# A change to a kernel

A Trainium2 kernel in raw Bass. Each change is traced through the code before it is run; then its result is given, and at the end why.

## The inputs

From the reference program:

~~~python
D_MODEL = 1024
BATCH = 1
SEQ = 1024
DEPTH = 1
DSA_HEADS = D_MODEL // 128
DSA_HEAD_DIM = 64
DSA_LATENT = D_MODEL // 8
IDX_HEADS = 4
IDX_DIM = 32
TOPK_MAX = 256
DIFF_HEADS = D_MODEL // 256
DIFF_QK_DIM = 64
DIFF_V_DIM = 2 * DIFF_QK_DIM
DSA_OUT = DSA_HEADS * DSA_HEAD_DIM
DIFF_OUT = DIFF_HEADS * DIFF_V_DIM
MIX_WIDTH = DSA_OUT + DIFF_OUT
IN_SPLITS = (DSA_HEADS * DSA_HEAD_DIM,
             DSA_LATENT,
             IDX_HEADS * IDX_DIM,
             IDX_DIM,
             IDX_HEADS,
             DIFF_HEADS * 2 * DIFF_QK_DIM,
             DIFF_HEADS * 2 * DIFF_QK_DIM,
             DIFF_HEADS * DIFF_V_DIM)
IN_WIDTH = sum(IN_SPLITS)
Q_BLOCK = 128
N_GROUPS = 4
EXPERTS_PER_GROUP = 8
N_EXPERTS = N_GROUPS * EXPERTS_PER_GROUP
EXPERT_TOPK = 2
D_EXPERT = D_MODEL // 4
EPS = 1e-6
kernel_name = "hybrid_dsa_diffattn_hmoe_block"
_drawn_inputs = setup_inputs
def setup_inputs(seed: int = 0) -> dict:
    key = jax.random.key(seed)
    ks = jax.random.split(key, 26)
    f32 = jnp.float32
    D = D_MODEL
    def nrm(k, shape, std):
        return jax.random.normal(k, shape, f32) * std
    def gain(k, shape):
        return 1.0 + 0.05 * jax.random.normal(k, shape, f32)
    return {
        "x": nrm(ks[0], (BATCH, SEQ, D), 1.0),
        "c": nrm(ks[1], (BATCH, D), 1.0),
        "w_ada": nrm(ks[2], (DEPTH, D, 6 * D), 0.5 * D ** -0.5),
        "b_ada": nrm(ks[3], (DEPTH, 6 * D), 0.02),
        "g_attn": gain(ks[4], (DEPTH, D)),
        "w_in": nrm(ks[5], (DEPTH, D, IN_WIDTH), D ** -0.5),
        "g_kv": gain(ks[6], (DEPTH, DSA_LATENT)),
        "w_uk": nrm(ks[7], (DEPTH, DSA_HEADS, DSA_LATENT, DSA_HEAD_DIM), DSA_LATENT ** -0.5),
        "w_uv": nrm(ks[8], (DEPTH, DSA_HEADS, DSA_LATENT, DSA_HEAD_DIM), DSA_LATENT ** -0.5),
        "lam_q1": nrm(ks[9], (DEPTH, DIFF_QK_DIM), 0.1),
        "lam_k1": nrm(ks[10], (DEPTH, DIFF_QK_DIM), 0.1),
        "lam_q2": nrm(ks[11], (DEPTH, DIFF_QK_DIM), 0.1),
        "lam_k2": nrm(ks[12], (DEPTH, DIFF_QK_DIM), 0.1),
        "g_sub": gain(ks[13], (DEPTH, DIFF_V_DIM)),
        "w_out": nrm(ks[14], (DEPTH, MIX_WIDTH, D), MIX_WIDTH ** -0.5),
        "g_moe": gain(ks[15], (DEPTH, D)),
        "w_group": nrm(ks[16], (DEPTH, D, N_GROUPS), D ** -0.5),
        "b_group": nrm(ks[17], (DEPTH, N_GROUPS), 0.01),
        "w_router": nrm(ks[18], (DEPTH, D, N_EXPERTS), D ** -0.5),
        "b_router": nrm(ks[19], (DEPTH, N_EXPERTS), 0.01),
        "w_gate": nrm(ks[20], (DEPTH, N_EXPERTS, D, D_EXPERT), D ** -0.5),
        "w_up": nrm(ks[21], (DEPTH, N_EXPERTS, D, D_EXPERT), D ** -0.5),
        "w_down": nrm(ks[22], (DEPTH, N_EXPERTS, D_EXPERT, D), D_EXPERT ** -0.5),
        "g_final": gain(ks[23], (D,)),
    }
def setup_inputs(seed=0):
    import zlib
    import numpy as np
    out = dict(_drawn_inputs(seed))
    spreads = {}
    factors = {'g_kv': 7.386,
     'lam_q1': 8.0,
     'lam_k1': 8.0,
     'lam_k2': 43.744,
     'g_sub': 5.134,
     'g_moe': 3.457,
     'b_group': 8.0,
     'b_router': 8.0,
     'lam_q2': 8.0}
    for name, (base, spread) in spreads.items():
        noise = np.random.default_rng([zlib.crc32(name.encode()), seed]).standard_normal(out[name].shape)
        drawn = base * np.exp(spread * noise) if base else spread * noise
        out[name] = __import__('jax').numpy.asarray(drawn.astype(out[name].dtype))
    for name, factor in factors.items():
        out[name] = (out[name] * factor).astype(out[name].dtype)
    return out
~~~

## The kernel

This version passes the check below. Parts that the changes do not touch are left out, as marked.

~~~python
import math
from contextlib import ExitStack
import concourse.bass as bass
from concourse import mybir
F32 = mybir.dt.float32
I32 = mybir.dt.int32
U32 = mybir.dt.uint32
ALU = mybir.AluOpType
ACT = mybir.ActivationFunctionType
AX_X = mybir.AxisListType.X
P = 128
BANK = 512
def tile_at(i):
    return ("diff", "dsa")[i // 32], i // 8 % 4, 7 - i % 8
def groups_of(i):
    kind, _, t = tile_at(i)
    step = 4 if kind == "diff" else 2
    return [(b, min(b + step, t + 1)) for b in range(0, t + 1, step)]
def behind(p):
    return 3 + 9 * p // 5
def on_dve(g):
    return g % 3 == 2
def hybrid_layer(nc, x, c, w_ada, b_ada, g_attn, w_in, g_kv, w_uk, w_uv, lam_q1, lam_k1, lam_q2, lam_k2,
                 g_sub, w_out, g_moe, w_group, b_group, w_router, b_router, w_gate, w_up, w_down, g_final, out):
    _, S, D = x.shape
    T = S // P
    KC = D // P
    _, NH, LAT, DH = w_uk.shape
    DV = g_sub.shape[1]
    QD = lam_q1.shape[1]
    NG = w_group.shape[2]
    NE = w_router.shape[2]
    EPG = NE // NG
    NR = NG + NE
    DE = w_gate.shape[3]
    IH = 4
    ID = 32
    OFF_LAT = NH * DH
    OFF_FQ = OFF_LAT + LAT + IH * ID + ID + IH
    NIDX = OFF_FQ - OFF_LAT
    DIFF = (w_in.shape[2] - OFF_FQ) // 3
    NDIFF = DIFF // DV
    TOPK = min(256, S // 4)
    T0 = TOPK // P
    EPS = 1e-6
    LAM0 = 0.8 - 0.6 * math.exp(0.0)
    NEG = -1e30
    LOW = -3.0e38
    FIXED = 4
    WIDE = 10
    PAIRS = (NE - FIXED - WIDE) // 2
    EXTRA = 3
    RING = 5
    NOV = 21
    BODY = FIXED + WIDE + PAIRS
    NSTEP = BODY + EXTRA
    NT = BODY + NOV
    MODC = 2 * KC
    NROW = 6 * D // BANK - 4
    HALVES = 2 * (3 * DIFF + NH * DH) // P
    KV = NH + T
    UNITS = 4
    NA = 2 * UNITS * T
    GROUPS = [0]
    for i in range(NA):
        GROUPS.append(GROUPS[-1] + len(groups_of(i)))
    assert HALVES == 32 and KV == 16 and D == 1024 and S == 1024 and DH == 64 and QD == 64 and DV == 128 and LAT == 128
    wide = iter(range(FIXED, FIXED + WIDE))
# ... lines 69 to 73 left out
    first_w, at = [], 0
# ... lines 75 to 80 left out
    sel_tiles = list(range(T0, T))
    sc_off, at = {}, 0
# ... lines 83 to 85 left out
    SCW = at
    NS = len(sel_tiles)
    ONACT = 2
    ONDVE = NS - ONACT
    h2_dram = nc.dram_tensor("h2_rows", [S, D], F32, kind="Internal").ap()
    mod_dram = nc.dram_tensor("modulation_row", [1, NROW * BANK], F32, kind="Internal").ap()
    y_dram = nc.dram_tensor("expert_rows", [NT * P, D], F32, kind="Internal").ap()
    ctx = ExitStack()
    with ctx:
        def sb(name, shape, dt=F32):
            return ctx.enter_context(nc.sbuf_tensor(name, shape, dt))
        def sem(name):
            return ctx.enter_context(nc.semaphore(name))
        class Chain:
            def __init__(self, eng, s):
                self.eng, self.s, self.base, self.n = eng, s, 0, 0
            def __call__(self, ins):
                ins.then_inc(self.s, 1)
                self.n += 1
                self.eng.wait_ge(self.s, self.base + self.n)
            def loop(self, u, per):
                self.start = self.n if isinstance(self.base, int) and self.base == 0 else self.start
                self.base, self.n, self.per = self.start + u * per, 0, per
            def leave(self, times, late=0):
                assert self.n == self.per - late, (self.n, self.per, late)
                self.n, self.base = self.start + times * self.per - late, 0
        HT = sb("HT", [P, KC, S])
        QKV = sb("QKV", [P, 6 * 4096])
        X = sb("X", [P, 8192])
        SC = sb("SC", [P, SCW])
        BIAS = sb("BIAS", [P, 3, S])
        R = sb("R", [P, S])
        ident = sb("ident", [P, P])
        ones = sb("ones", [P, P])
        before = sb("before", [P, P])
# ... lines 121 to 157 left out
        PS = ctx.enter_context(nc.psum_tensor("PS", [P, 8, BANK], F32))
# ... lines 159 to 161 left out
        WI = QKV[:, 4 * 4096:4 * 4096 + KC * NIDX].rearrange("p (j n) -> p j n", j=KC)
        brow = QKV[0:1, 18720:18720 + 2 * BANK].rearrange("p (a n) -> p a n", a=2)
        mrow = [QKV[0:1, a:a + BANK] for a in (22560, 23072, 23584, 19744)]
        WIK = QKV[:, 5 * 4096:5 * 4096 + KC * P].rearrange("p (j n) -> p j n", j=KC)
        WD = QKV[:, 5 * 4096 + 1024:5 * 4096 + 1024 + KC * (LAT + IH)].rearrange("p (j n) -> p j n", j=KC)
        XT = X[:, :].rearrange("p (t d) -> p t d", t=T)
        iqT = X[:, 0:S]
        ikT = X[:, S:2 * S]
        ckvT, ckv = X[:, 0:S], X[:, 2 * S:3 * S]
        RL = X[:, 3 * S:5 * S].rearrange("p (a n) -> p a n", a=2)
        WS = X[:, 5 * S:7 * S].rearrange("p (a j n) -> p a j n", a=2, j=KC)
        zero_rows = X[:, 7 * S:8 * S]
# ... lines 174 to 177 left out
        HF = HT[:, :, :].rearrange("p k n -> p (k n)")
        sc_buf = [X[:, 2 * S * n:2 * S * (n + 1)].rearrange("p (m n) -> p m n", m=2) for n in range(3)]
        PT = X[:, 6 * S:8 * S].rearrange("p (g n) -> p g n", g=4)
# ... lines 181 to 188 left out
        def score_bank(i):
            t = tile_at(i)[2]
            return i % 2 if t < 4 else 0
        def score_banks_free(i):
            both_small = i >= 1 and tile_at(i)[2] < 4 and tile_at(i - 1)[2] < 4
            return 2 * (i - 1) if both_small else 2 * i
        def probs_ready(i):
            return i + 1 if i < NA // 2 else NA // 2 + 2 * (i + 1 - NA // 2)
        def bias_slot(i, m):
            return i // T % 2 if i < NA // 2 else (2 * (i - NA // 2) + m + 2) % 3
        sel_tmp = [[BIAS[:, i, :] for i in range(3)], [X[:, S * i:S * (i + 1)] for i in (2, 3, 4)]]
        def dist(t):
            return R[:, S - P * (t + 1):S]
        consts, pchain = sem("consts"), sem("pchain")
# ... lines 203 to 205 left out
        vec_in, acc_cols, ada_done, acc_rows, acc_pool, arow_ps, arow_sb = (
            sem(n) for n in ("vec_in", "acc_cols", "ada_done", "acc_rows", "acc_pool", "arow_ps", "arow_sb"))
        b_in, row_out = [sem(f"b_in{i}") for i in range(2)], [sem(f"row_out{i}") for i in range(4)]
# ... lines 209 to 211 left out
        wi_in, ws_in = sem("wi_in"), [sem(f"ws_in{i}") for i in range(2)]
# ... lines 213 to 217 left out
        iqk_ps, iqk_sb, lat_ps, lat_sb, lat_sq, lat_rstd, ckv_done = (
            sem(n) for n in ("iqk_ps", "iqk_sb", "lat_ps", "lat_sb", "lat_sq", "lat_rstd", "ckv_done"))
        ckvT_ps, ckvT_sb = sem("ckvT_ps"), sem("ckvT_sb")
        ix_ps, ix_relu, ix_acc, ix_mask = sem("ix_ps"), sem("ix_relu"), sem("ix_acc"), sem("ix_mask")
        kv_ps, kv_sb, pj_ps, pj_sb = sem("kv_ps"), sem("kv_sb"), sem("pj_ps"), sem("pj_sb")
# ... lines 223 to 249 left out
        WGU = [w.rearrange("p (g c n) -> p c g n", g=2, c=KC) for w in gu_at]
        WDN = [w.rearrange("p (c n) -> p c n", c=2) for w in dn_at]
# ... lines 252 to 274 left out
        win_d = w_in[0].rearrange("(j p) n -> p j n", p=P)
        def gate_up_load(sp, e, b):
            for dst, src in ((gu_at[b][:, 0:2048], wg_d), (gu_at[b][:, 2048:4096], wu_d)):
                sp.dma_start(dst, src[bass.ds(e, 1)].rearrange("o p n -> (o p) n")).then_inc(gu_in[b], 16)
        def down_load(sp, e, b):
            sp.dma_start(dn_at[b], wd_d[bass.ds(e, 1)].rearrange("o p n -> (o p) n")).then_inc(dn_in[b], 16)
        eid_done = sem("eid_done")
        passed, zero_done, fill_out = sem("passed"), sem("zero_done"), sem("fill_out")
        def settle(eng):
            eng.sem_inc(passed, 1)
        block = ctx.enter_context(nc.Block())
        @block.sync
        def _(sp):
# ... lines 288 to 291 left out
            for t in range(0, T, 2):
                sp.dma_start(XT[:, t:t + 2, :], x[0, P * t:P * (t + 2), :].rearrange("(t p) d -> p t d", p=P)
                             ).then_inc(x_in[t // 2], 16)
            sp.dma_start(WI, win_d[:, :, OFF_LAT:OFF_FQ]).then_inc(wi_in, 16)
            def ada_load(i):
                sp.dma_start(ada[i % 4], w_ada[0, :, BANK * i:BANK * (i + 1)].rearrange("(j p) n -> p j n", p=P)
                             ).then_inc(ada_in[i % 4], 16)
            def b_load(r):
                sp.dma_start(brow[:, r % 2, :], b_ada[:, BANK * (4 + r):BANK * (5 + r)]).then_inc(b_in[r % 2], 16)
            for i in range(4):
                ada_load(i)
            for r in range(2):
                b_load(r)
            for i in range(4):
                sp.wait_ge(ada_done, i + 1)
                ada_load(4 + i)
            for r in range(NROW):
                if r == 4:
                    sp.wait_ge(xt_ps, 2 * KC)
                    for i in range(2):
                        sp.dma_start(WS[:, i], win_d[:, :, P * i:P * (i + 1)]).then_inc(ws_in[i], 16)
                sp.wait_ge(arow_sb, r + 1)
                sp.dma_start(mod_dram[:, BANK * r:BANK * (r + 1)], mrow[r % 4]).then_inc(row_out[r % 4], 16)
                if r + 2 < NROW:
                    b_load(r + 2)
                if r + 4 < NROW:
                    ada_load(8 + r)
            for i in range(2, 4):
                sp.wait_ge(pj_ps, 2 * (i - 1))
                sp.dma_start(WS[:, i % 2], win_d[:, :, P * i:P * (i + 1)]).then_inc(ws_in[i % 2], 16)
            sp.wait_ge(zero_done, 1)
            for j in range(NOV - EXTRA - 12):
                sp.dma_start(y_dram[(NSTEP + j) * P:(NSTEP + j + 1) * P, :], zero_rows).then_inc(fill_out, 16)
            with sp.Fori(2, 8) as a:
                for b in range(2):
                    sp.wait_ge(pj_ps, 4 * a + 2 * b - 2)
                    sp.dma_start(WS[:, b], win_d[:, :, bass.ds(a * (2 * P) + (OFF_FQ + P * (b - 4)), P)]
                                 ).then_inc(ws_in[b], 16)
                    sp.dma_start(y_dram[bass.ds(a * (2 * P) + (BODY + NOV - 16 + b) * P, P), :], zero_rows
                                 ).then_inc(fill_out, 16)
            sp.wait_ge(qk_done, NA)
            sp.dma_start(wo, w_out[0].rearrange("(k p) n -> p k n", p=P)).then_inc(wo_in, 16)
            for i in range(4):
                sp.wait_ge(row_out[i], 4 * NROW)
            sp.wait_ge(pv_done, GROUPS[NA // 2])
            sp.dma_start(mod_rows[:, 0:D], mod_dram[:, 0:D].partition_broadcast(P).rearrange("p o n -> p (o n)")
                         ).then_inc(vec_in, 16)
            sp.wait_ge(pv_done, GROUPS[NA])
            for t in range(T):
                sp.dma_start(XT[:, t, :], x_d[t]).then_inc(x_in[min(t, 1)], 16)
                if t == 0:
                    sp.dma_start(mod_rows[:, D:4 * D], mod_dram[:, D:4 * D].partition_broadcast(P).rearrange(
# ... lines 344 to 357 left out
            def store(n, row, b):
                sp.wait_ge(y_sb, n + 1)
                sp.dma_start(y_dram[bass.ds(row, P), :], ysb[b]).then_inc(y_out[b], 16)
            def expert_of(w):
                step = max(n for n in range(NSTEP) if first_w[n] <= w)
                tile, half = order[step], w - first_w[step]
                if tile >= BODY:
                    sp.wait_ge(route_done, 2)
                    return sp.value_load(ovi[0:1, tile - BODY:tile - BODY + 1], min_val=0, max_val=NE - 1)
                r = tile if tile < FIXED + WIDE else 2 * tile - FIXED - WIDE + half
                sp.wait_ge(eid_done, 1)
                return sp.value_load(eid[0:1, r:r + 1], min_val=0, max_val=NE - 1)
            def after(step):
                return range(first_w[step] + RING, min(first_w[step + 1] + RING, first_w[NSTEP]))
            for i in range(2):
# ... lines 373 to 389 left out
            def overflow_load(j, b):
                e = sp.value_load(ovi[0:1, bass.ds(j, 1)], min_val=0, max_val=NE - 1)
                gate_up_load(sp, e, b)
                down_load(sp, e, b)
# ... lines 394 to 396 left out
            with sp.Fori(0, (NOV - EXTRA) // 2) as i:
                for b in range(2):
                    with sp.If(n_ov > 2 * i + (b + EXTRA)):
                        store(2 * i + (NSTEP + b), (2 * i + (NSTEP + b)) * P, b)
                        settle(sp)
                        with sp.If(n_ov > 2 * i + (b + EXTRA + 2)):
                            overflow_load(2 * i + (b + EXTRA + 2), b)
                        sp.wait_ge(y_out[b], i * 16 + 16 * (NSTEP // 2 + 1))
                        settle(sp)
            for b in range(2):
                sp.wait_ge(y_out[b], 16 * (NSTEP // 2))
            sp.sem_inc(rows_out, 1)
            for t in range(T):
# ... lines 410 to 413 left out
        def _(pool):
# ... lines 415 to 425 left out
            pool.iota(iota_p[:, :], pattern=[[1, P]], base=0, channel_multiplier=0,
                      allow_small_or_imprecise_dtypes=True).then_inc(consts, 1)
            pool.iota(iota_t[:, :], pattern=[[1, NT]], base=0, channel_multiplier=0,
                      allow_small_or_imprecise_dtypes=True).then_inc(consts, 1)
            pool.iota(tok[:, :], pattern=[[P, T]], base=0, channel_multiplier=1,
                      allow_small_or_imprecise_dtypes=True).then_inc(consts, 1)
            link(pool.iota(R[:, :], pattern=[[1, S]], base=P - S, channel_multiplier=-1,
                           allow_small_or_imprecise_dtypes=True))
            pool.affine_select(out=R[:, :], in_=R[:, :], compare_op=ALU.is_ge, fill=NEG, base=S - P,
                               pattern=[[-1, S]], channel_multiplier=1).then_inc(consts, 1)
            def rstd(col, n, width, scale=1.0):
                link(pool.tensor_scalar(ss[:, col:col + n], ss[:, col:col + n], 1.0 / width, EPS, ALU.mult, ALU.add))
                return pool.tensor_tensor(ss[:, col:col + n], ss[:, col:col + n], neghalf[:, 0:n], ALU.pow)
# ... lines 439 to 444 left out
            pool.tensor_copy(WD[:, :, 0:LAT], WI[:, :, 0:LAT]).then_inc(wcopy, 1)
            pool.tensor_copy(WD[:, :, LAT:LAT + IH], WI[:, :, NIDX - IH:NIDX]).then_inc(wcopy, 1)
            pool.wait_ge(xt_ps, 2 * KC)
            pool.memset(zero_rows, 0.0).then_inc(zero_done, 1)
            def chunk_sums(r):
                w = ada[r % 4]
                pool.wait_ge(ada_in[r % 4], 16 * (r // 4 + 2))
                for j in range(KC):
                    pool.tensor_scalar(w[:, j, :], w[:, j, :], cact[:, j:j + 1], 0.0, ALU.mult, ALU.add
                                       ).then_inc(pchain, 1)
                link.n += KC
                pool.wait_ge(pchain, link.n)
                for n in (4, 2):
                    link(pool.tensor_tensor(w[:, 0:n, :], w[:, 0:n, :], w[:, n:2 * n, :], ALU.add))
                pool.tensor_tensor(w[:, 0, :], w[:, 0, :], w[:, 1, :], ALU.add).then_inc(acc_pool, 1)
# ... lines 460 to 470 left out
            def diff_bias(u):
                pool.tensor_scalar(BIAS[:, u % 2, :], R[:, :], 2.0 ** (-8 * (u + 1) / NDIFF), 0.0, ALU.mult, ALU.add
                                   ).then_inc(bias_diff, 1)
            def dsa_bias(j):
                i, m = NA // 2 + j // 2, j % 2
                _, u, t = tile_at(i)
                w = P * (t + 1)
                src = SC[:, sc_off[t]:sc_off[t] + w] if t >= T0 else dist(t)
                pool.wait_ge(max_done, NA + j - 2 if j >= 2 else 2 * T * (UNITS - 1))
                pool.tensor_scalar(BIAS[:, bias_slot(i, m), 0:w], src, 2.0 ** (-8 * (2 * u + m + 1) / NH), 0.0,
                                   ALU.mult, ALU.add).then_inc(bias_dsa, 1)
            def o_scale(i):
                b = i % 2
                pool.wait_ge(o_square, i + 1)
                link(pool.tensor_scalar(oss[:, 2 + b:3 + b], oss[:, b:b + 1], 1.0 / DV, EPS, ALU.mult, ALU.add))
                pool.tensor_tensor(oss[:, 2 + b:3 + b], oss[:, 2 + b:3 + b], neghalf[:, 0:1], ALU.pow
                                   ).then_inc(o_rstd, 1)
            for i, t in enumerate(sel_tiles):
# ... lines 489 to 494 left out
                pool.tensor_tensor(sc, run, dist(t), ALU.add).then_inc(sel_done, 1)
            pool.wait_ge(sel_done, NS)
            diff_bias(0)
            diff_bias(1)
# ... lines 499 to 520 left out
            def gather(n):
                if n >= 2:
                    pool.wait_ge(t_ps, n - 1)
                pool.indirect_dma_start(out=xg[n % 2], out_offset=None, in_=h2_dram,
                                        in_offset=bass.IndirectOffsetOnAxis(
                                            ap=lst[:, order[n]:order[n] + 1].bitcast(U32), axis=0)
                                        ).then_inc(xg_in[n % 2], 16)
            def overflow_gather(n, i, b):
                pool.wait_ge(t_ps, n - 1)
                pool.tensor_copy(idx[:, b:b + 1], lst[:, bass.ds(n, 1)]).then_inc(idx_done, 1)
                pool.wait_ge(idx_done, 2 * i + (b + 1))
                settle(pool)
                pool.indirect_dma_start(out=xg[b], out_offset=None, in_=h2_dram,
                                        in_offset=bass.IndirectOffsetOnAxis(ap=idx[:, b:b + 1].bitcast(U32), axis=0)
                                        ).then_inc(xg_in[b], 16)
# ... lines 536 to 550 left out
            def fetch(t):
                for k in range(2):
                    pool.indirect_dma_start(out=yg[t % 4][k], out_offset=None, in_=y_dram,
                                            in_offset=bass.IndirectOffsetOnAxis(
                                                ap=slot[:, k, t:t + 1].bitcast(U32), axis=0)
                                            ).then_inc(yg_in[t % 4], 16)
# ... lines 557 to 565 left out
        def _(act):
# ... lines 567 to 575 left out
            act.wait_ge(cols_sb, 1)
            act.activation(cexp[:, :], cols[:, MODC:MODC + KC], ACT.Exp, scale=-1.0).then_inc(cexp_done, 1)
            for t in range(T):
                act.wait_ge(x_in[t // 2], 16)
# ... lines 580 to 587 left out
            for g in range(0, 2 * KC, 2):
                act.wait_ge(xt_ps, g + 1)
                act.activation(HT[:, g // 2, 0:BANK], PS[:, g % 4, :], ACT.Identity, bias=mod[:, g // 2:g // 2 + 1],
                               scale=sc1[:, g // 2:g // 2 + 1]).then_inc(xt_act, 1)
            act.wait_ge(lam_ready, 2)
            act.activation(lam2[:, 2:4], lam2[:, 0:2], ACT.Exp).then_inc(lam_exp, 1)
            for n in range(4):
                act.wait_ge(iqk_ps, n + 1)
                act.activation((iqT if n < 2 else ikT)[:, BANK * (n % 2):BANK * (n % 2 + 1)], PS[:, n, :], ACT.Copy
                               ).then_inc(iqk_sb, 1)
            for t in range(T):
                act.wait_ge(lat_sb, 2 * t + 2)
                if t:
                    act.wait_ge(lat_sq, t)
                act.activation(BIAS[:, 2, 0:LAT], X[:, 2 * S + LAT * t:2 * S + LAT * (t + 1)], ACT.Square,
                               accum_out=ss[:, T + t:T + t + 1]).then_inc(lat_sq, 1)
            for n in range(IH * NS):
                t = sel_tiles[n // IH]
                act.wait_ge(ix_ps, n + 1)
                if n >= 2:
                    act.wait_ge(ix_acc, n - 1)
                act.activation(RL[:, n % 2, 0:P * (t + 1)],
                               PS[:, 2 * (n % IH):2 * (n % IH) + 2, :].rearrange("p a n -> p (a n)")[:, 0:P * (t + 1)],
                               ACT.Relu, scale=ID ** -0.5).then_inc(ix_relu, 1)
            for r in range(4, NROW):
                act.wait_ge(arow_ps, r + 1)
                act.wait_ge(row_out[r % 4], 16)
                act.activation(mrow[r % 4], PS[0:1, 6 + r % 2, :], ACT.Copy).then_inc(arow_sb, 1)
            def keep_projected(p):
                if p == HALVES // 2:
                    for i in range(4):
                        act.wait_ge(row_out[i], 4 * NROW)
                at = 2 * 4096 + BANK * p
                act.wait_ge(pj_ps, p + 1)
                act.activation(QKV[:, at:at + BANK], PS[:, p % 4, :], ACT.Copy, scale=DH ** -0.5 if p < HALVES // 2 else 1.0
                               ).then_inc(pj_sb, 1)
            def keep_kv(n):
                dst = QKV[:, k_at["dsa"] + BANK * n:k_at["dsa"] + BANK * (n + 1)] if n < 2 * UNITS else vd[:, n - 2 * UNITS, :]
                act.wait_ge(kv_ps, n + 1)
                act.activation(dst, PS[:, 4 + n % 2, :], ACT.Copy).then_inc(kv_sb, 1)
            act.wait_ge(ix_acc, IH * NS)
            act.wait_ge(ix_mask, NS)
            for step in range(32):
                act.wait_ge(trial_set, step + 1)
                for k in range(ONACT):
                    i, n = ONDVE + k, ONACT * step + k
                    t = sel_tiles[i]
                    w = P * (t + 1)
                    if n >= 2:
                        act.wait_ge(act_counted, n - 1)
                    act.activation(RL[:, n % 2, 0:w], SC[:, sc_off[t]:sc_off[t] + w], ACT.Sign,
                                   bias=tk[:, 4, i:i + 1].bitcast(F32), scale=-1.0, accum_out=cnt[:, 0, i:i + 1]
                                   ).then_inc(act_counted, 1)
                if step == 1:
                    for n in range(2):
                        act.wait_ge(ckvT_ps, n + 1)
                        act.activation(ckvT[:, BANK * n:BANK * (n + 1)], PS[:, 4 + n, :], ACT.Copy
                                       ).then_inc(ckvT_sb, 1)
                for p in range(HALVES):
                    if behind(p) == step:
                        keep_projected(p)
                        if 2 <= p < KV + 2:
                            keep_kv(p - 2)
            for p in range(HALVES):
                if behind(p) >= 32:
                    keep_projected(p)
                    if 2 <= p < KV + 2:
                        keep_kv(p - 2)
            def exp(i, m):
                sc = sc_buf[i % 3][:, m, 0:P * (tile_at(i)[2] + 1)]
                act.wait_ge(max_done, 2 * i + m + 1)
                act.activation(sc, sc, ACT.Exp, bias=nmx[:, i % 4, m:m + 1], scale=-1.0,
                               accum_out=rs[:, i % 4, m:m + 1]).then_inc(exp_done, 1)
            def keep_turned(i, j):
                g, (b0, b1) = GROUPS[i] + j, groups_of(i)[j]
                w = P * (b1 - b0) * (1 if i < NA // 2 else 2)
                act.wait_ge(tr_done, g + 1)
                if g >= 4:
                    act.wait_ge(pv_done, g - 3)
                act.activation(PT[:, g % 4, 0:w], PS[:, 4 + g % 2, 0:w], ACT.Copy).then_inc(pt_act, 1)
            def square(i):
                act.wait_ge(pv_done, GROUPS[i + 1])
                if i >= 2:
                    act.wait_ge(o_rstd, i - 1)
                if i >= 1:
                    act.wait_ge(o_square, i)
                act.activation(osq[:, :], PS[:, 6 + i % 2, 0:DV], ACT.Square, accum_out=oss[:, i % 2:i % 2 + 1]
                               ).then_inc(o_square, 1)
            def copy_out(i):
                _, u, t = tile_at(i)
                act.wait_ge(ot_done, i + 1)
                act.activation(HT[:, UNITS + u, P * t:P * (t + 1)], PS[:, 6 + i % 2, 256:384], ACT.Copy
                               ).then_inc(ot_copied, 1)
            def copy_half(h):
                act.wait_ge(pv_done, GROUPS[NA // 2 + 4 * h + 4])
                act.activation(HT[:, h // 2, BANK * (1 - h % 2):BANK * (2 - h % 2)], PS[:, 6 + h % 2, :], ACT.Copy
                               ).then_inc(half_copied, 1)
            for i in range(2):
                for m in range(2):
                    exp(i, m)
            act.wait_ge(fill_out, 16 * (NOV - EXTRA))
            for i in range(NA):
                n = len(groups_of(i))
# ... lines 691 to 726 left out
            def ev_t(e, b):
                act.wait_ge(t_ps, e + 1)
                if not isinstance(e, int) or e >= 2:
                    act.wait_ge(gu_ps, e - 1)
                act.activation(hgT[b], PS[:, 0:2, :].rearrange("p a n -> p (a n)"), ACT.Copy).then_inc(t_sb, 1)
            def ev_sg(e, b):
                act.wait_ge(gu_ps, e + 1)
                if not isinstance(e, int) or e >= 2:
                    act.wait_ge(hid_done, e - 1)
                act.activation(sg[b], PS[:, 2 + b, 0:DE], ACT.Sigmoid).then_inc(sg_done, 1)
            def ev_h(e, b):
                act.wait_ge(ht_ps, e + 1)
                if not isinstance(e, int) or e >= 2:
                    act.wait_ge(dn_ps, e - 1)
                act.activation(hidT[b], PS[:, 4 + 3 * b, 0:DE], ACT.Copy).then_inc(ht_sb, 1)
            ev_t(0, 0)
            ev_sg(0, 0)
# ... lines 744 to 767 left out
        def _(dve):
# ... lines 769 to 779 left out
            def ada_sums(b, count):
                w = ada[b]
                link(dve.tensor_scalar(w[:, 0, :], w[:, 0, :], cact[:, 0:1], None, ALU.mult))
                for j in range(1, KC):
                    link(dve.scalar_tensor_tensor(out=w[:, 0, :], in0=w[:, j, :], scalar=cact[:, j:j + 1],
                                                  in1=w[:, 0, :], op0=ALU.mult, op1=ALU.add))
                dve.sem_inc(count, 1)
            def keep_row(r):
                dve.wait_ge(arow_ps, r + 1)
                dve.wait_ge(b_in[r % 2], 16 * (r // 2 + 1))
                dve.tensor_tensor(mrow[r % 4], PS[0:1, 6 + r % 2, :], brow[:, r % 2, :], ALU.add
                                  ).then_inc(arow_sb, 1)
# ... lines 792 to 847 left out
            def threshold(src, done, value):
                link(dve.tensor_scalar(mask.bitcast(I32), src.bitcast(I32), 31, -1, ALU.arith_shift_right,
                                       ALU.bitwise_xor))
                dve.scalar_tensor_tensor(out=thr.bitcast(I32), in0=mask.bitcast(I32), scalar=-2147483648,
                                         in1=src.bitcast(I32), op0=ALU.bitwise_or, op1=ALU.bitwise_xor
                                         ).then_inc(done, 1)
                dve.wait_ge(done, value)
# ... lines 855 to 942 left out
            def keep_turned(i, j):
                g, (b0, b1) = GROUPS[i] + j, groups_of(i)[j]
                w = P * (b1 - b0) * (1 if i < NA // 2 else 2)
                dve.wait_ge(tr_done, g + 1)
                if g >= 4:
                    dve.wait_ge(pv_done, g - 3)
                dve.tensor_copy(PT[:, g % 4, 0:w], PS[:, 4 + g % 2, 0:w]).then_inc(pt_dve, 1)
            def sub_norm(i):
                b = i % 2
                dve.wait_ge(o_rstd, i + 1)
                if i >= 2:
                    dve.wait_ge(ot_done, i - 1)
                dve.scalar_tensor_tensor(out=osb[:, b, :], in0=PS[:, 6 + b, 0:DV], scalar=oss[:, 2 + b:3 + b],
                                         in1=gsub[:, :], op0=ALU.mult, op1=ALU.mult).then_inc(o_done, 1)
# ... lines 957 to 1017 left out
            def over(a, n):
                return a.unsqueeze(2).to_broadcast([P, T, n])
# ... lines 1020 to 1057 left out
            def by_expert(a):
                return a.unsqueeze(1).to_broadcast([P, T, NE])
# ... lines 1060 to 1135 left out
            dve.wait_ge(lst_ps, 1)
            dve.tensor_copy(lst[:, :], PS[:, 2, 0:NT]).then_inc(route_done, 1)
            link(dve.tensor_tensor(ovt, ov_end.unsqueeze(1).to_broadcast([P, NOV + 1, NE]),
                                   iota_t[:, 0:NOV + 1].unsqueeze(2).to_broadcast([P, NOV + 1, NE]), ALU.is_le))
# ... lines 1140 to 1149 left out
            def ev_hid(e, b):
                dve.wait_ge(sg_done, e + 1)
                if not isinstance(e, int) or e >= 1:
                    dve.wait_ge(hid_done, e)
                if not isinstance(e, int) or e >= 2:
                    dve.wait_ge(ht_ps, e - 1)
                dve.tensor_tensor(hh, PS[:, 2 + b, 0:DE], sg[b], ALU.mult).then_inc(hh_done, 1)
                dve.wait_ge(hh_done, e + 1)
                dve.tensor_tensor(hid[b], hh, PS[:, 2 + b, DE:2 * DE], ALU.mult).then_inc(hid_done, 1)
            def ev_y(e, b, stored):
                dve.wait_ge(dn_ps, e + 1)
                dve.wait_ge(y_out[b], stored * 16)
                dve.tensor_tensor(ysb[b], PS[:, 5:7, :].rearrange("p a n -> p (a n)"), rows[3], ALU.mult
                                  ).then_inc(y_sb, 1)
# ... lines 1164 to 1190 left out
        def _(pe):
# ... lines 1192 to 1196 left out
            for g in range(2 * KC):
                j, half = g // 2, g % 2
                if g >= 4:
                    pe.wait_ge(xt_act if half == 0 else xt_dve, (g - 4) // 2 + 1)
                for i in range(4):
                    end = pe.transpose(PS[:, g % 4, P * i:P * (i + 1)], XT[:, 4 * half + i, P * j:P * (j + 1)],
# ... lines 1203 to 1214 left out
            for n in range(4):
# ... lines 1216 to 1218 left out
                end.then_inc(iqk_ps, 1)
            def ada_row(r):
                if r >= 4:
                    pe.wait_ge(acc_pool, r - 3)
                else:
                    pe.wait_ge(acc_rows, r + 1)
                if r >= 2:
                    pe.wait_ge(arow_sb, r - 1)
                end = pe.matmul(PS[0:1, 6 + r % 2, :], ones[:, 0:1], ada[r % 4][:, 0, :], start=True, stop=(r < 4))
                if r >= 4:
                    pe.wait_ge(b_in[r % 2], 16 * (r // 2 + 1))
                    end = pe.matmul(PS[0:1, 6 + r % 2, :], ones[0:1, 0:1], brow[:, r % 2, :], start=False, stop=True)
                end.then_inc(arow_ps, 1)
            for r in range(4):
                ada_row(r)
            for t in range(T):
                if t >= 2:
                    pe.wait_ge(lat_sb, 2 * (t - 1))
                for j in range(KC):
                    end = pe.matmul(PS[:, 4 + t % 2, 0:LAT + IH], HT[:, j, P * t:P * (t + 1)], WD[:, j, :],
                                     start=(j == 0), stop=(j == KC - 1))
                end.then_inc(lat_ps, 1)
            pe.wait_ge(iqk_sb, 4)
            pe.wait_ge(lat_sb, 2 * T)
            pe.wait_ge(arow_sb, 4)
            for i, t in enumerate(sel_tiles):
                w = P * (t + 1)
                for c0 in range(0, w, BANK):
                    c1 = min(c0 + BANK, w)
                    for h in range(IH):
                        if i >= 1 and c0 == 0:
                            pe.wait_ge(ix_relu, IH * (i - 1) + h + 1)
                        rows_h = slice(ID * h, ID * (h + 1))
                        end = pe.matmul(PS[:, 2 * h + c0 // BANK, 0:c1 - c0], iqT[rows_h, P * t:P * (t + 1)],
                                        ikT[rows_h, c0:c1], start=True, stop=True)
                        if c1 == w:
                            end.then_inc(ix_ps, 1)
            pe.wait_ge(ix_relu, IH * NS)
            for r in range(4, NROW):
                ada_row(r)
            def project(b, half):
                for j in range(KC):
                    end = pe.matmul(PS[:, 2 * b + half, :], WS[:, b, j, :], HT[:, j, BANK * half:BANK * (half + 1)],
                                     start=(j == 0), stop=(j == KC - 1))
                end.then_inc(pj_ps, 1)
            def project_rows(b, half):
                for i in range(4):
                    t = 4 * half + i
                    for j in range(KC):
                        end = pe.matmul(PS[:, 2 * b + half, P * i:P * (i + 1)], HT[:, j, P * t:P * (t + 1)],
                                         WS[:, b, j, :], start=(j == 0), stop=(j == KC - 1))
                end.then_inc(pj_ps, 1)
            def turn_latent():
                pe.wait_ge(ckv_done, T)
                for n in range(2):
                    for i in range(4):
                        end = pe.transpose(PS[:, 4 + n, P * i:P * (i + 1)], ckv[:, P * (4 * n + i):P * (4 * n + i + 1)],
                                            ident[:, :])
                    end.then_inc(ckvT_ps, 1)
            def keys_values(n):
                if n < 2:
                    pe.wait_ge(ckvT_sb, 2)
                else:
                    pe.wait_ge(kv_sb, n - 1)
                if n < 2 * UNITS:
                    pe.matmul(PS[:, 4 + n % 2, :], wuk[:, n // 2 * 2:n // 2 * 2 + 2, :].rearrange("p h d -> p (h d)"),
                              ckvT[:, BANK * (n % 2):BANK * (n % 2 + 1)], start=True, stop=True).then_inc(kv_ps, 1)
                else:
                    t = n - 2 * UNITS
                    pe.matmul(PS[:, 4 + n % 2, :], ckvT[:, P * t:P * (t + 1)],
                              wuv[:, :, :].rearrange("p h d -> p (h d)"), start=True, stop=True).then_inc(kv_ps, 1)
            for p in range(HALVES):
                slab = p // 2
                if p % 2 == 0:
                    pe.wait_ge(ws_in[slab % 2], 16 * (slab // 2 + 1))
                if p >= 4:
                    pe.wait_ge(pj_sb, p - 3)
                (project if slab < 12 else project_rows)(slab % 2, p % 2)
                if p == 0:
                    turn_latent()
                elif 2 <= p < KV + 2:
                    keys_values(p - 2)
            pe.wait_ge(kv_sb, 2 * UNITS + T)
            pe.wait_ge(pj_sb, 32)
            def qk(i):
                kind, u, t = tile_at(i)
                w, n = P * (t + 1), score_bank(i)
                if i >= 1:
                    pe.wait_ge(max_done, score_banks_free(i))
                for c0 in range(0, w, BANK):
                    c1 = min(c0 + BANK, w)
                    for m in range(2):
                        rows_m = slice(DH * m, DH * (m + 1))
                        q0, k0 = q_at[kind] + S * u + P * t, k_at[kind] + S * u
                        end = pe.matmul(PS[:, 2 * m + n + c0 // BANK, 0:c1 - c0], QKV[rows_m, q0:q0 + P],
                                         QKV[rows_m, k0 + c0:k0 + c1], start=True, stop=True)
                        if c1 == w:
                            end.then_inc(qk_done, 1)
            def kept(g):
                if on_dve(g):
                    pe.wait_ge(pt_dve, g // 3 + 1)
                else:
                    pe.wait_ge(pt_act, g - g // 3 + 1)
            def turn(i, j):
                g, (b0, b1) = GROUPS[i] + j, groups_of(i)[j]
                pe.wait_ge(probs_done, probs_ready(i))
                if g >= 2:
                    kept(g - 2)
                for m in range(1 if i < NA // 2 else 2):
                    for b in range(b0, b1):
                        c0 = P * (b - b0 + m * (b1 - b0))
                        end = pe.transpose(PS[:, 4 + g % 2, c0:c0 + P], sc_buf[i % 3][:, m, P * b:P * (b + 1)],
                                            ident[:, :])
                end.then_inc(tr_done, 1)
# ... lines 1333 to 1354 left out
            def turn_out(i):
                pe.wait_ge(o_done, i + 1)
                pe.transpose(PS[:, 6 + i % 2, 256:384], osb[:, i % 2, :], ident[:, :]).then_inc(ot_done, 1)
# ... lines 1358 to 1404 left out
            pe.matmul(PS[:, 0, 0:T * NE], before[:, :], chosen, start=True, stop=True)
            pe.matmul(PS[:, 1, 0:T * NE], ones[:, :], chosen, start=True, stop=True).then_inc(sel_ps, 1)
            for i in range(2 * T):
                pe.wait_ge(oh_done, 2 * i + 2 if i < T + 2 else i + T + 3)
                if i >= T + 2:
                    pe.wait_ge(oht_done, i - T - 1)
# ... lines 1411 to 1413 left out
            def turn_rows(e, b, arrived):
                pe.wait_ge(xg_in[b], arrived)
                if not isinstance(e, int) or e >= 1:
                    pe.wait_ge(t_sb, e)
                for c_ in range(KC):
                    end = pe.transpose(PS[:, c_ // 4, P * (c_ % 4):P * (c_ % 4 + 1)],
                                        xg[b].rearrange("p (k c) -> p c k", c=KC)[:, c_, :], ident[:, :])
                end.then_inc(t_ps, 1)
# ... lines 1422 to 1434 left out
            def turn_hidden(e, b):
                pe.wait_ge(hid_done, e + 1)
                if not isinstance(e, int) or e >= 2:
                    pe.wait_ge(ht_sb, e - 1)
                for c_ in range(2):
                    end = pe.transpose(PS[:, 4 + 3 * b, P * c_:P * (c_ + 1)],
                                        hid[b].rearrange("p (k c) -> p c k", c=2)[:, c_, :], ident[:, :])
                end.then_inc(ht_ps, 1)
# ... lines 1443 to 1456 left out
            def weights_of(n):
                ws = range(first_w[n], first_w[n + 1])
                return [w % RING for w in ws], [16 * (w // RING + 1) for w in ws]
# ... lines 1460 to 1480 left out
_INS = ["x", "c", "w_ada", "b_ada", "g_attn", "w_in", "g_kv", "w_uk", "w_uv", "lam_q1", "lam_k1", "lam_q2", "lam_k2",
        "g_sub", "w_out", "g_moe", "w_group", "b_group", "w_router", "b_router", "w_gate", "w_up", "w_down", "g_final"]
def kernel(**inputs):
# ... lines 1484 to 1489 left out
    for name in _INS:
        a = _np.ascontiguousarray(inputs[name])
        arrays[f"in_{name}_dram"] = a
        args.append(nc.dram_tensor(f"in_{name}_dram", a.shape, _mybir.dt.from_np(a.dtype), kind="ExternalInput").ap())
    shape = inputs["x"].shape
    args.append(nc.dram_tensor("out_0_dram", shape, _mybir.dt.float32, kind="ExternalOutput").ap())
# ... lines 1496 to 1499 left out
~~~

## The check

Each version is built for the chip and then run in the instruction-level simulator with its race detector on. The run must end, and the outputs must be finite and agree with the reference within bounds. A version can fail by a data race, a semaphore race, a deadlock, NaN or inf, wrong values, a read of memory that it has not written, or a refusal by the build. The simulator fills memory that was never written with NaN and refuses most reads of bytes that still belong to an earlier tile.

## Change 1, to the kernel above

~~~diff
--- before.py
+++ after.py
@@ -16,8 +16,10 @@
     kind, _, t = tile_at(i)
     step = 4 if kind == "diff" else 2
     return [(b, min(b + step, t + 1)) for b in range(0, t + 1, step)]
+def half_bank(p):
+    return 4 + p if p < 4 else p % 4
 def behind(p):
-    return 3 + 9 * p // 5
+    return 3 + 9 * (p - 4) // 5 if p >= 4 else -1
 def on_dve(g):
     return g % 3 == 2
 def hybrid_layer(nc, x, c, w_ada, b_ada, g_attn, w_in, g_kv, w_uk, w_uv, lam_q1, lam_k1, lam_q2, lam_k2,
@@ -607,24 +609,26 @@
                 if n >= 2:
                     act.wait_ge(ix_acc, n - 1)
                 act.activation(RL[:, n % 2, 0:P * (t + 1)],
-                               PS[:, 2 * (n % IH):2 * (n % IH) + 2, :].rearrange("p a n -> p (a n)")[:, 0:P * (t + 1)],
+                               PS[:, 2 * (n % 2):2 * (n % 2) + 2, :].rearrange("p a n -> p (a n)")[:, 0:P * (t + 1)],
                                ACT.Relu, scale=ID ** -0.5).then_inc(ix_relu, 1)
-            for r in range(4, NROW):
-                act.wait_ge(arow_ps, r + 1)
-                act.wait_ge(row_out[r % 4], 16)
-                act.activation(mrow[r % 4], PS[0:1, 6 + r % 2, :], ACT.Copy).then_inc(arow_sb, 1)
             def keep_projected(p):
                 if p == HALVES // 2:
                     for i in range(4):
                         act.wait_ge(row_out[i], 4 * NROW)
                 at = 2 * 4096 + BANK * p
                 act.wait_ge(pj_ps, p + 1)
-                act.activation(QKV[:, at:at + BANK], PS[:, p % 4, :], ACT.Copy, scale=DH ** -0.5 if p < HALVES // 2 else 1.0
+                act.activation(QKV[:, at:at + BANK], PS[:, half_bank(p), :], ACT.Copy, scale=DH ** -0.5 if p < HALVES // 2 else 1.0
                                ).then_inc(pj_sb, 1)
             def keep_kv(n):
                 dst = QKV[:, k_at["dsa"] + BANK * n:k_at["dsa"] + BANK * (n + 1)] if n < 2 * UNITS else vd[:, n - 2 * UNITS, :]
                 act.wait_ge(kv_ps, n + 1)
                 act.activation(dst, PS[:, 4 + n % 2, :], ACT.Copy).then_inc(kv_sb, 1)
+            for p in range(4):
+                keep_projected(p)
+            for r in range(4, NROW):
+                act.wait_ge(arow_ps, r + 1)
+                act.wait_ge(row_out[r % 4], 16)
+                act.activation(mrow[r % 4], PS[0:1, 6 + r % 2, :], ACT.Copy).then_inc(arow_sb, 1)
             act.wait_ge(ix_acc, IH * NS)
             act.wait_ge(ix_mask, NS)
             for step in range(32):
@@ -638,7 +642,7 @@
                     act.activation(RL[:, n % 2, 0:w], SC[:, sc_off[t]:sc_off[t] + w], ACT.Sign,
                                    bias=tk[:, 4, i:i + 1].bitcast(F32), scale=-1.0, accum_out=cnt[:, 0, i:i + 1]
                                    ).then_inc(act_counted, 1)
-                if step == 1:
+                if step == 2:
                     for n in range(2):
                         act.wait_ge(ckvT_ps, n + 1)
                         act.activation(ckvT[:, BANK * n:BANK * (n + 1)], PS[:, 4 + n, :], ACT.Copy
@@ -646,13 +650,13 @@
                 for p in range(HALVES):
                     if behind(p) == step:
                         keep_projected(p)
-                        if 2 <= p < KV + 2:
-                            keep_kv(p - 2)
+                        if 6 <= p < KV + 6:
+                            keep_kv(p - 6)
             for p in range(HALVES):
                 if behind(p) >= 32:
                     keep_projected(p)
-                    if 2 <= p < KV + 2:
-                        keep_kv(p - 2)
+                    if 6 <= p < KV + 6:
+                        keep_kv(p - 6)
             def exp(i, m):
                 sc = sc_buf[i % 3][:, m, 0:P * (tile_at(i)[2] + 1)]
                 act.wait_ge(max_done, 2 * i + m + 1)
@@ -1238,24 +1242,6 @@
                     end = pe.matmul(PS[:, 4 + t % 2, 0:LAT + IH], HT[:, j, P * t:P * (t + 1)], WD[:, j, :],
                                      start=(j == 0), stop=(j == KC - 1))
                 end.then_inc(lat_ps, 1)
-            pe.wait_ge(iqk_sb, 4)
-            pe.wait_ge(lat_sb, 2 * T)
-            pe.wait_ge(arow_sb, 4)
-            for i, t in enumerate(sel_tiles):
-                w = P * (t + 1)
-                for c0 in range(0, w, BANK):
-                    c1 = min(c0 + BANK, w)
-                    for h in range(IH):
-                        if i >= 1 and c0 == 0:
-                            pe.wait_ge(ix_relu, IH * (i - 1) + h + 1)
-                        rows_h = slice(ID * h, ID * (h + 1))
-                        end = pe.matmul(PS[:, 2 * h + c0 // BANK, 0:c1 - c0], iqT[rows_h, P * t:P * (t + 1)],
-                                        ikT[rows_h, c0:c1], start=True, stop=True)
-                        if c1 == w:
-                            end.then_inc(ix_ps, 1)
-            pe.wait_ge(ix_relu, IH * NS)
-            for r in range(4, NROW):
-                ada_row(r)
             def project(b, half):
                 for j in range(KC):
                     end = pe.matmul(PS[:, 2 * b + half, :], WS[:, b, j, :], HT[:, j, BANK * half:BANK * (half + 1)],
@@ -1267,6 +1253,32 @@
                     for j in range(KC):
                         end = pe.matmul(PS[:, 2 * b + half, P * i:P * (i + 1)], HT[:, j, P * t:P * (t + 1)],
                                          WS[:, b, j, :], start=(j == 0), stop=(j == KC - 1))
+                end.then_inc(pj_ps, 1)
+            def index_pair(i, a):
+                t = sel_tiles[i]
+                w = P * (t + 1)
+                n = IH * i + 2 * a
+                for c0 in range(0, w, BANK):
+                    c1 = min(c0 + BANK, w)
+                    for h in range(2):
+                        if n >= 2 and c0 == 0:
+                            pe.wait_ge(ix_relu, n - 1 + h)
+                        rows_h = slice(ID * (2 * a + h), ID * (2 * a + h + 1))
+                        end = pe.matmul(PS[:, 2 * h + c0 // BANK, 0:c1 - c0], iqT[rows_h, P * t:P * (t + 1)],
+                                        ikT[rows_h, c0:c1], start=True, stop=True)
+                        if c1 == w:
+                            end.then_inc(ix_ps, 1)
+            pe.wait_ge(iqk_sb, 4)
+            pe.wait_ge(lat_sb, 2 * T)
+            pe.wait_ge(arow_sb, 4)
+            for p in range(4):
+                if p % 2 == 0:
+                    pe.wait_ge(ws_in[p // 2], 16)
+                for q in range(3):
+                    index_pair((3 * p + q) // 2, (3 * p + q) % 2)
+                    for j in range(3 * q, min(3 * q + 3, KC)):
+                        end = pe.matmul(PS[:, half_bank(p), :], WS[:, p // 2, j, :],
+                                        HT[:, j, BANK * (p % 2):BANK * (p % 2 + 1)], start=(j == 0), stop=(j == KC - 1))
                 end.then_inc(pj_ps, 1)
             def turn_latent():
                 pe.wait_ge(ckv_done, T)
@@ -1287,17 +1299,22 @@
                     t = n - 2 * UNITS
                     pe.matmul(PS[:, 4 + n % 2, :], ckvT[:, P * t:P * (t + 1)],
                               wuv[:, :, :].rearrange("p h d -> p (h d)"), start=True, stop=True).then_inc(kv_ps, 1)
-            for p in range(HALVES):
+            for p in range(4, HALVES):
                 slab = p // 2
                 if p % 2 == 0:
                     pe.wait_ge(ws_in[slab % 2], 16 * (slab // 2 + 1))
-                if p >= 4:
+                if p >= 8:
                     pe.wait_ge(pj_sb, p - 3)
+                elif p == 4:
+                    pe.wait_ge(ix_relu, IH * NS)
                 (project if slab < 12 else project_rows)(slab % 2, p % 2)
-                if p == 0:
+                if p == 4:
+                    pe.wait_ge(pj_sb, 4)
+                    for r in range(4, NROW):
+                        ada_row(r)
                     turn_latent()
-                elif 2 <= p < KV + 2:
-                    keys_values(p - 2)
+                elif 6 <= p < KV + 6:
+                    keys_values(p - 6)
             pe.wait_ge(kv_sb, 2 * UNITS + T)
             pe.wait_ge(pj_sb, 32)
             def qk(i):
~~~

### Trace

1. Hunks in order.
 - `half_bank` and `behind`: halves 0..3 map to banks 4..7, the rest to `p % 4`; the drain step is shifted by four halves.
 - ACT relu: the source bank becomes `2 * (n % 2)`.
 - ACT row copies (`mrow`, `arow_sb`) move behind four early `keep_projected` calls. `keep_projected` reads `half_bank(p)` and writes QKV columns 8192 + 512p.
 - ACT threshold loop: the `ckvT` copy moves to step 2, and `keep_kv` pairs with p - 6.
 - PE: the old indexer block and `ada_row(4..7)` are removed. `index_pair` and a loop over halves 0..3 on banks 4..7 are added.
 - PE main loop starts at 4. `ada_row(4..7)` and `turn_latent` now sit after the projection of p == 4; `keys_values(p - 6)`.

2. Index pair coverage. `3 * p + q` runs 0..11, so (i, a) runs (0,0), (0,1), (1,0) ... (5,1). With T0 = 2 and T = 8, NS = 6 and IH * NS = 24 head tiles, so each appears once. The chunks j are 0..2, 3..5 and 6..7: eight steps, start at 0 and stop at 7.

3. Is a score bank overwritten before ACT drains it? For (i, a), n = 4i + 2a, and head h has global number n + h in banks 2h and 2h + 1. ACT reads `2 * (n % 2)`, the same pair, since n is even at h = 0.
 The previous user is number n + h - 2, whose relu brings `ix_relu` to n + h - 1. The code waits `ix_relu, n - 1 + h`. At n = 2 that is 1 then 2; at n = 12 it is 11 and 12; at n = 22 it is 21 and 22. The chunk c0 = 512 follows the same wait. This closes.

4. Which sees `ix_ps` first? Each head adds one at `c1 == w`, head 0 before head 1. For w = 384 that is the single chunk; for w = 1024 it is the second. The TensorE page states matmuls complete in program order, so `ix_ps >= n + 1` covers the first chunk too.

5. Banks 4..7 for the early halves. The latent used 4 and 5, drained by `lat_sb, 2 * T`; rows 2 and 3 used 6 and 7, drained by `arow_sb, 4`. Banks 0..3 held the index projections, drained by `iqk_sb, 4`. All three waits stand before the new loop. The accumulating groups sit in other banks than the index pairs, and a `first_mm` clears only its own bank, as the Trainium skill's PSUM page says. Closed.

6. Does WS hold slabs 0 and 1 early enough? SP loads `WS[:, i]` at `r == 4`, before `sp.wait_ge(arow_sb, 5)`. It needs `xt_ps, 2 * KC` and `arow_sb` 4, both independent of the new PE loop. The waits `ws_in[0] >= 16` and `ws_in[1] >= 16` are met.

7. ACT against PE over the first four halves. ACT runs all 24 relus, then waits `pj_ps` 1..4. PE does not wait `pj_sb` inside that loop; of ACT's signals it waits only `ix_relu` there. `pj_ps` reaches 4.

8. The p == 4 trip. Here slab = 2 and PE executes `pe.wait_ge(ws_in[slab % 2], 16 * (slab // 2 + 1))`, that is `ws_in[0] >= 32`. Who supplies the second 16? SP: `for i in range(2, 4): sp.wait_ge(pj_ps, 2 * (i - 1))` then the load into `WS[:, i % 2]`. The `pj_ps >= 2` part is met.
 That loop, however, stands after `for r in range(NROW)`, and NROW = 6 * 1024 / 512 - 4 = 8. Each trip executes `sp.wait_ge(arow_sb, r + 1)`. At r = 4 SP has issued slabs 0 and 1 and needs `arow_sb >= 5`.

9. Who makes the fifth `arow_sb`? ACT's `for r in range(4, NROW)` does so after `arow_ps, 5`. `arow_ps` rises only in `ada_row`. PE ran `ada_row(0..3)` early; `ada_row(4)` is now inside `if p == 4:`, after `project` and hence after `ws_in[0] >= 32`.
 The cycle is: PE waits for slab 2, SP's load of slab 2 waits for row 4, row 4 waits for PE. In the removed version `ada_row(4..7)` ran before any projection, so SP left the row loop first.

10. Could another load raise `ws_in[0]`? The printed loads are slabs 0 and 1, slabs 2 and 3, and slabs 4..15 in `sp.Fori(2, 8)`: sixteen slabs, exactly HALVES / 2 = 16. The later ones follow the row loop too. Could DVE's `keep_row` give a fifth `arow_sb`? Its calls are not printed, but it waits `arow_ps, r + 1` first, which needs `ada_row(4)` for r = 4. The cycle stays closed.

11. Early writes of QKV. `keep_projected(0..3)` writes columns 8192..10239 before rows 4..7 are turned. The definition of `ada` is left out. Four buffers of 8 x 512 columns need 16384. QKV below WI (column 16384) has exactly that; the other printed large tensors are in use at that time. An overlap with one `ada` buffer is therefore likely.
 PE's read of it is ordered after the ACT write by `pj_sb, 4`, so it would give a spoilt row. Whether Pool's `chunk_sums` is ordered before the ACT write depends on who increments `ix_acc`, which is left out. A race there is possible but not shown.

12. Remaining places. For p = 5..7, the banks 1..3 are free by `ix_relu, 24` at p == 4. For p = 8, `pj_sb >= 5` frees bank 0. `turn_latent` uses banks 4 and 5 after `pj_sb, 4`; `keys_values(0)` at p = 6 waits `ckvT_sb, 2`. `ada_row(4)` uses bank 6 after `pj_sb, 4`. ACT at step 2 waits `ckvT_ps` before half 4 at step 3, and PE gives it after half 4's projection without needing its drain. These order correctly but are never reached.

13. Weighing. The possible fault is an unordered write over an `ada` buffer, dependent on lines left out. The certain fault is the three-way wait of steps 8 to 10, met on every schedule. The forecast is that PE stops at `ws_in[0] >= 32` with SP at `arow_sb >= 5` and ACT at `arow_ps >= 5`, so the run hangs.

Verdict before the run: it deadlocks (chance of passing: 2 in 100).

### Result

The version failed with a data race.

~~~text
RaceCondition: Single-core race (core 0)
WRITE(QKV) without proper synchronization with prior op WRITE(QKV) which is Pool instruction #60, but this WRITE is only synchronized with Pool instructions through #24.
Prior Instruction I-1533 :  PL TensorTensor wait:S[pchain]>=35 out=[dt.float32@QKV_set+8192:[[24576, 128], [1, 512]]] in=[dt.float32@QKV_set+8192:[[24576, 128], [1, 512]], dt.float32@QKV_set+8704:[[24576, 128], [1, 512]]] op=AluOpType.add  update:S[acc_pool]++1
Current Instruction I-2329 : ACT Activation wait:S[pj_ps]>=1 out=[dt.float32@QKV_set+8192:[[24576, 128], [1, 512]]] in=[dt.float32@PS_set+2048:[[4096, 128], [1, 512]], 0, 0.125, 0] func=ActivationFunctionType.Copy  update:S[pj_sb]++1
~~~

## Trying a fix

Step 11 found it: ACT I-2329, half 0's `keep_projected`, overwrites QKV+8192 beside Pool #60, I-1533; its `pj_ps` >= 1 orders ACT only through Pool #24. Drains must follow the row copies, so rows need free banks and an earlier place, which also breaks steps 8-10's cycle.

~~~diff
--- before.py
+++ after.py
@@ -624,12 +624,12 @@
                 act.wait_ge(kv_ps, n + 1)
                 act.activation(dst, PS[:, 4 + n % 2, :], ACT.Copy).then_inc(kv_sb, 1)
-            for p in range(4):
-                keep_projected(p)
             for r in range(4, NROW):
                 act.wait_ge(arow_ps, r + 1)
                 act.wait_ge(row_out[r % 4], 16)
-                act.activation(mrow[r % 4], PS[0:1, 6 + r % 2, :], ACT.Copy).then_inc(arow_sb, 1)
+                act.activation(mrow[r % 4], PS[0:1, r % 2, :], ACT.Copy).then_inc(arow_sb, 1)
             act.wait_ge(ix_acc, IH * NS)
             act.wait_ge(ix_mask, NS)
+            for p in range(4):
+                keep_projected(p)
             for step in range(32):
                 act.wait_ge(trial_set, step + 1)
@@ -1229,8 +1229,9 @@
                 if r >= 2:
                     pe.wait_ge(arow_sb, r - 1)
-                end = pe.matmul(PS[0:1, 6 + r % 2, :], ones[:, 0:1], ada[r % 4][:, 0, :], start=True, stop=(r < 4))
+                bank = (6 if r < 4 else 0) + r % 2
+                end = pe.matmul(PS[0:1, bank, :], ones[:, 0:1], ada[r % 4][:, 0, :], start=True, stop=(r < 4))
                 if r >= 4:
                     pe.wait_ge(b_in[r % 2], 16 * (r // 2 + 1))
-                    end = pe.matmul(PS[0:1, 6 + r % 2, :], ones[0:1, 0:1], brow[:, r % 2, :], start=False, stop=True)
+                    end = pe.matmul(PS[0:1, bank, :], ones[0:1, 0:1], brow[:, r % 2, :], start=False, stop=True)
                 end.then_inc(arow_ps, 1)
             for r in range(4):
@@ -1300,4 +1301,7 @@
                     pe.matmul(PS[:, 4 + n % 2, :], ckvT[:, P * t:P * (t + 1)],
                               wuv[:, :, :].rearrange("p h d -> p (h d)"), start=True, stop=True).then_inc(kv_ps, 1)
+            pe.wait_ge(ix_relu, IH * NS)
+            for r in range(4, NROW):
+                ada_row(r)
             for p in range(4, HALVES):
                 slab = p // 2
@@ -1307,10 +1311,8 @@
                     pe.wait_ge(pj_sb, p - 3)
                 elif p == 4:
-                    pe.wait_ge(ix_relu, IH * NS)
+                    pe.wait_ge(arow_sb, NROW)
                 (project if slab < 12 else project_rows)(slab % 2, p % 2)
                 if p == 4:
                     pe.wait_ge(pj_sb, 4)
-                    for r in range(4, NROW):
-                        ada_row(r)
                     turn_latent()
                 elif 6 <= p < KV + 6:
~~~

Waiting for `arow_ps` 8 puts the early drains after Pool's last sum and PE's last row read. Rows 4..7 use banks 0 and 1 after `ix_relu` 24, while halves 0..3 stay in 4..7; `arow_sb` 8 frees banks 0 and 1 for halves 4 and 5. SP can then load slab 2. Left-out users of QKV or PSUM remain the main risk; the printed counts close, so a pass is likely. Chance of passing: 85 in 100.

The patched version passed the check.

The pass, with no run on a chip, confirms that the patch cures the race; the cycle of steps 8 to 10 was never run alone. "Drains must follow the row copies" is too strong: PE's read of row 6, `arow_ps` 7, is enough for the likely `ada[2]`. The patch gives up the early drains, putting them even after `ix_acc` and `ix_mask`, which this race does not need. Left-out lines may also use these QKV columns and PSUM banks; for those the patch rests on the pass alone.

## Why change 1 failed

Engines run unsynchronized (the Trainium skill's architecture page), so a reused buffer needs a signal chain from its last user. The kernel before the change had `acc_pool` to PE's `ada_row`, then `arow_ps` to ACT's row loop, before any `keep_projected`. A chip would be harmed: Pool last destroys half 0, while ACT last spoils the sum that a later `ada_row`, likely that of row 6, would read if PE got that far.

The trace in hindsight. Step 11 found the place but called the race "possible but not shown", and step 13 ranked the hang first. Step 11 leaned on `ix_acc` without following the signal printed for this buffer: `acc_pool`, then `ada_row`, then `arow_ps`, then ACT. It also noted that PE reads the row after `pj_sb, 4`; since that later `ada_row` needs the sum, the write comes too early in either order.

Step 13 also missed when each fault is met. The race is met at ACT's `pj_ps>=1`, the first early half, and ACT makes all four early writes before it can stop at `arow_ps >= 5`, even with PE already waiting at p == 4. The hang is complete only once ACT has stopped there too.

The cycle of steps 8 to 10 does follow from the code, though no run shows it. The patched version lacks it: `ada_row(4..7)` runs before the p == 4 trip, needing `ix_relu` 24 but not slab 2, so SP can leave its row loop and load that slab.

To carry over. When a wait loop is moved behind writes that used to follow it, list every engine whose work it ordered before those writes, and check aliased buffers at the earliest moved write before ranking a later hang as the first failure.
